# A change to a kernel

A Trainium2 kernel in raw Bass. Each change is traced through the code before it is run; then its result is given, and at the end why.

## The inputs

From the reference program:

~~~python
D_MODEL = 1024
BATCH = 1
SEQ = 1024
DEPTH = 1
HEAD_DIM = 64
DSA_HEADS = 8
IDX_HEADS = 8
IDX_DIM = 64
TOPK_MAX = 256
SWA_HEADS = 8
SWA_KV_HEADS = 2
WINDOW = 128
BLOCK = 128
MEM_TOKENS = 256
MEM_HEADS = 4
MEM_HEAD_DIM = D_MODEL // MEM_HEADS
D_MIX = (DSA_HEADS + SWA_HEADS) * HEAD_DIM
D_FF = 4 * D_MODEL
ROPE_THETA = 10000.0
LN_EPS = 1e-5
DEEPNORM_ALPHA = (2.0 * DEPTH) ** 0.25
DEEPNORM_BETA = (8.0 * DEPTH) ** -0.25
IN_SIZES = (DSA_HEADS * HEAD_DIM, HEAD_DIM, HEAD_DIM,
            IDX_HEADS * IDX_DIM, IDX_DIM, IDX_HEADS,
            SWA_HEADS * HEAD_DIM, SWA_KV_HEADS * HEAD_DIM, SWA_KV_HEADS * HEAD_DIM)
IN_COLS = sum(IN_SIZES)
kernel_name = "hymba_dsa_swa_sink_deepnorm_layer"
_drawn_inputs = setup_inputs
def setup_inputs(seed: int = 0) -> dict:
    key = jax.random.key(seed)
    ks = jax.random.split(key, 20)
    f32 = jnp.float32
    n = lambda k, shape, s: jax.random.normal(k, shape, f32) * s
    x = n(ks[0], (BATCH, SEQ, D_MODEL), 1.0)
    mem = n(ks[1], (BATCH, MEM_TOKENS, D_MODEL), 1.0)
    positions = jnp.broadcast_to(jnp.arange(SEQ, dtype=jnp.int32)[None, :], (BATCH, SEQ))
    return {
        "x": x,
        "mem": mem,
        "positions": positions,
        "w_in": n(ks[2], (DEPTH, D_MODEL, IN_COLS), D_MODEL ** -0.5),
        "b_in": n(ks[3], (DEPTH, IN_COLS), 0.01),
        "swa_sinks": n(ks[4], (DEPTH, SWA_HEADS), 0.5),
        "w_o": n(ks[5], (DEPTH, D_MIX, D_MODEL), D_MIX ** -0.5 * DEEPNORM_BETA),
        "ln1_g": 1.0 + n(ks[6], (DEPTH, D_MODEL), 0.02),
        "ln1_b": n(ks[7], (DEPTH, D_MODEL), 0.02),
        "wq_mem": n(ks[8], (DEPTH, D_MODEL, D_MODEL), D_MODEL ** -0.5),
        "wk_mem": n(ks[9], (DEPTH, D_MODEL, D_MODEL), D_MODEL ** -0.5),
        "wv_mem": n(ks[10], (DEPTH, D_MODEL, D_MODEL), D_MODEL ** -0.5),
        "wo_mem": n(ks[11], (DEPTH, D_MODEL, D_MODEL), D_MODEL ** -0.5 * DEEPNORM_BETA),
        "ln2_g": 1.0 + n(ks[12], (DEPTH, D_MODEL), 0.02),
        "ln2_b": n(ks[13], (DEPTH, D_MODEL), 0.02),
        "w_up": n(ks[14], (DEPTH, D_MODEL, D_FF), D_MODEL ** -0.5 * DEEPNORM_BETA),
        "w_down": n(ks[15], (DEPTH, D_FF, D_MODEL), D_FF ** -0.5 * DEEPNORM_BETA),
        "ln3_g": 1.0 + n(ks[16], (DEPTH, D_MODEL), 0.02),
        "ln3_b": n(ks[17], (DEPTH, D_MODEL), 0.02),
    }
def setup_inputs(seed=0):
    import zlib
    import numpy as np
    out = dict(_drawn_inputs(seed))
    spreads = {}
    factors = {'b_in': 8.0,
     'swa_sinks': 8.0,
     'ln1_g': 2.723,
     'ln1_b': 2.851,
     'ln2_g': 7.972,
     'ln2_b': 7.419,
     'ln3_g': 8.168,
     'ln3_b': 8.213}
    for name, (base, spread) in spreads.items():
        noise = np.random.default_rng([zlib.crc32(name.encode()), seed]).standard_normal(out[name].shape)
        drawn = base * np.exp(spread * noise) if base else spread * noise
        out[name] = __import__('jax').numpy.asarray(drawn.astype(out[name].dtype))
    for name, factor in factors.items():
        out[name] = (out[name] * factor).astype(out[name].dtype)
    return out
~~~

## The kernel

This version passes the check below. Parts that the changes do not touch are left out, as marked.

~~~python
import numpy as np
import concourse.bass as bass
from concourse import mybir
from concourse.alu_op_type import AluOpType as ALU
from contextlib import ExitStack
# ... lines 6 to 11 stand in the diff
SEQ = 1024
D = 1024
FF = 4096
HEAD = 64
HEADS = 8
MEM = 256
MEM_HEADS = 4
MEM_HEAD = D // MEM_HEADS
TOPK = 256
NT = SEQ // P
NK = D // P
HALF = 512
ALPHA = 2.0 ** 0.25
LN_EPS = 1e-5
SCALE = HEAD ** -0.5
# ... lines 27 to 33 stand in the diff
C_V, C_K, C_IQ, C_DQ, C_SQ = 0, 1, 2, 4, 6
C_MEM = 8
C_MIX = C_MEM + 4 * MEM_HEADS
C_G = C_MIX + 4
C_U = C_G + 4
C_MLP = C_U + 4
# ... lines 40 to 49 left out
    for j, what in enumerate(("dkik", "sk")):
        units += [(C_K, j, (what, 0), hf) for hf in range(2)]
    for chunk, what in ((C_IQ, "iq"), (C_DQ, "dq"), (C_SQ, "sq")):
# ... lines 53 to 55 left out
ROPE = rope_units()
N_ROPE_FIRST = 4 + 8
BIAS_COLUMN = {("dkik", 0): 0, ("sk", 0): 1}
# ... lines 59 to 62 left out
HEAD_ROW = {"keys": 0, "iq": 2 * P, "D": 6 * P, "S": 10 * P}
IDX = [(i, h) for i in range(FIRST_TOPK_TILE, NT) for h in range(HEADS)]
ATT = [("S", i, h) for i in range(NT) for h in range(HEADS)]
ATT += [("D", i, h) for i in range(NT) for h in range(HEADS)]
def keys_of(unit):
    kind, i, _ = unit
    if kind == "D":
        return 0, i + 1
    return (i - 1, 2) if i else (0, 1)
# ... lines 72 to 78 stand in the diff
L_DOWN = L_GEMM + 3 * 2 * NT
T_ROT = 0
T_ATT = []
_n = T_ROT + len(ROPE)
for _u in ATT:
    T_ATT.append(_n)
# ... lines 85 to 90 stand in the diff
        last[c] = ("A", A_ROPE + r)
    for h in range(MEM_HEADS):
        for what, use in enumerate((0, 1, 5, 9)):
            last[C_MEM + 4 * h + what] = ("A", A_MEM + 10 * h + use)
# ... lines 95 to 106 left out
def build_layer(nc, a):
    def place(name, shape, dtype, kb):
        return nc.alloc_sbuf_tensor_at(name, shape, dtype, offset=base + int(kb * 1024))
    base = (nc.sbuf_base + 63) // 64 * 64
    ctx = ExitStack()
    with ctx:
        def sem(name):
            return ctx.enter_context(nc.semaphore(name))
# ... lines 115 to 130 left out
        roped = [place(f"roped{s}", [P, HALF], F32, 156 + 2 * s) for s in range(2)]
        score, at = {}, 160.0
        for i in range(FIRST_TOPK_TILE, NT):
            score[i] = place(f"score{i}", [P, (i + 1) * P], F32, at)
# ... lines 135 to 141 stand in the diff
        b_v = place("b_v", [P, V_COLS], F32, 120)
        act_hi = place("act_hi", [P, NT, NK, P], F32R, 112)
        act_lo = place("act_lo", [P, NT, NK, P], F32R, 144)
        v_all = place("v_all", [P, NT, V_COLS], F32, 176.5)
# ... lines 146 to 149 left out
        prob = [place(f"prob{s}", [P, SEQ], F32, 183 + 4 * s) for s in range(2)]
        kv_hi = [place(f"kv_hi{s}", [P, 2, MEM], F32R, 191 + 4 * s) for s in range(2)]
        kv_lo = [place(f"kv_lo{s}", [P, 2, MEM], F32R, 193 + 4 * s) for s in range(2)]
        stage_out = [place(f"stage_out{s}", [P, HALF], F32, 199 + 2 * s) for s in range(2)]
# ... lines 154 to 162 stand in the diff
        x_res = [place(f"x_res{s}", [P, HALF], F32, 200.5 + 2 * s) for s in range(2)]
        p_work = [place(f"p_work{s}", [P, HALF], F32, 200.5 + 2 * s) for s in range(2)]
        hid_hi = [place(f"hid_hi{s}", [P, 2, HALF], F32R, 176.5 + 8 * s) for s in range(2)]
        hid_lo = [place(f"hid_lo{s}", [P, 2, HALF], F32R, 180.5 + 8 * s) for s in range(2)]
# ... lines 167 to 188 left out
        ring_l = [ctx.enter_context(nc.psum_tensor(f"ring_l{s}", [P, 2 * HALF], F32)) for s in range(2)]
        ring_t = [ctx.enter_context(nc.psum_tensor(f"ring_t{s}", [P, HALF], F32)) for s in range(2)]
        ring_a = [ctx.enter_context(nc.psum_tensor(f"ring_a{s}", [P, HALF], F32)) for s in range(2)]
        l_full, l_free = sems("l_full", 2), sems("l_free", 2)
        t_full, t_free = sems("t_full", 2), sems("t_free", 2)
        a_full, a_free = sems("a_full", 2), sems("a_free", 2)
        def freed(eng, sem2, n):
            if n >= 2:
                eng.wait_ge(sem2[n % 2], n // 2)
        def filled(eng, sem2, n):
            eng.wait_ge(sem2[n % 2], n // 2 + 1)
        def emptied(eng, sem2, n):
            eng.wait_ge(sem2[n % 2], n // 2 + 1)
        def chunk_used(eng, c):
            if c == C_V:
                eng.wait_ge(v_full, NT)
# ... lines 205 to 213 stand in the diff
                  ring_l[1][:, 0:HALF], ring_l[1][:, HALF:]]
        v_full = sem("v_full")
        v_done = sem("v_done")
        q_rounded = sem("q_rounded")
        q_split = sem("q_split")
        qk_stored = sems("qk_stored", 2)
        keys_in = sem("keys_in")
        q_in = sems("q_in", 3)
        consts_in = sem("consts_in")
        pos_in = sem("pos_in")
        mem_in = sem("mem_in")
        x_in = sems("x_in", NK)
        x_hi_done = sem("x_hi_done")
        x_lo_done = sem("x_lo_done")
        mem_hi_done = sem("mem_hi_done")
        mem_lo_done = sem("mem_lo_done")
        raw_in = sems("raw_in", 2)
        w_rounded = sem("w_rounded")
        w_ready = sem("w_ready")
        trig_steps = sem("trig_steps")
        trig_done = sem("trig_done")
        rope_done = sem("rope_done")
        relu_done = sem("relu_done")
        dve_step = sem("dve_step")
        kv_hi_done = sem("kv_hi_done")
        staged = sem("staged")
# ... lines 240 to 245 stand in the diff
        x_res_in = sems("x_res_in", 2)
        gb_in = sem("gb_in")
        bn_done = sem("bn_done")
        std_done = sem("std_done")
        ln_done = sem("ln_done")
        mem_bias_done = sem("mem_bias_done")
        mem_prob_done = sem("mem_prob_done")
        sq_done = sem("sq_done")
        hid_hi_done = sem("hid_hi_done")
        hid_ready = sem("hid_ready")
        out_done = sem("out_done")
        qk_dram = nc.dram_tensor("qk_dram", [2, 14 * P, SEQ], F32, kind="Internal").ap()
        g_dram = nc.dram_tensor("g_dram", [NK, P, D], F32, kind="Internal").ap()
        u_dram = nc.dram_tensor("u_dram", [NK, P, D], F32, kind="Internal").ap()
# ... lines 260 to 266 left out
        def source_of(c):
# ... lines 268 to 279 left out
            f, what = divmod(c - C_MLP, 2)
# ... lines 281 to 283 left out
        def _(sp):
            def load_gb(n):
                sp.dma_start(gamma[:], a["gamma"][n].partition_broadcast(P)).then_inc(gb_in, 16)
                sp.dma_start(beta[:], a["beta"][n].partition_broadcast(P)).then_inc(gb_in, 16)
            def load_queries(j):
                if j < NT - FIRST_TOPK_TILE:
                    row, i = HEAD_ROW["iq"], FIRST_TOPK_TILE + j
                    units = N_ROPE_FIRST
                else:
                    kind, i, _ = ATT[(j - (NT - FIRST_TOPK_TILE)) * HEADS]
                    row = HEAD_ROW[kind]
                    units = len(ROPE)
                for s in range(2):
                    sp.wait_ge(qk_stored[s], 32 * (units // 2))
                if j >= 3:
                    filled(sp, l_full, (j - 3) * HEADS + HEADS - 1)
                for part in range(2):
# ... lines 301 to 306 stand in the diff
                for j in range(4):
                    for part, key in enumerate((key_hi[j], key_lo[j])):
                        for half in range(2):
                            sp.dma_start(key[half * HEAD:(half + 1) * HEAD, :].bitcast(F32),
                                         qk_dram[part, j * HEAD:(j + 1) * HEAD, :]).then_inc(keys_in, 16)
            sp.dma_start(pos_i[:], a["positions"].partition_broadcast(P)).then_inc(pos_in, 16)
            sp.dma_start(inv_freq[:], a["inv_freq"]).then_inc(pos_in, 16)
            sp.dma_start(raw[0][:, 0:columns_of(0)], source_of(0)).then_inc(raw_in[0], 16)
            for k in range(NK):
                sp.dma_start(x_raw[k][:], a["x_t"][k]).then_inc(x_in[k], 16)
            sp.dma_start(b_v[:], a["bias_v"].partition_broadcast(P)).then_inc(consts_in, 16)
            sp.dma_start(sinks[:], a["sinks"].partition_broadcast(P)).then_inc(consts_in, 16)
# ... lines 319 to 342 stand in the diff
                    load_gb(1)
                if c == C_MLP + 2:
                    sp.wait_ge(ln_done, 2 * NT)
                    load_gb(2)
                sp.wait_ge(w_ready, c - 1)
                dst = raw[c % 2][:, 0:columns_of(c)]
                if C_G <= c < C_MLP:
                    dst = dst.rearrange("p (k n) -> p k n", k=4)
                sp.dma_start(dst, source_of(c)).then_inc(raw_in[c % 2], 16)
            for t in range(NT):
                sp.wait_ge(ln_done, 2 * NT + t + 1)
                sp.dma_start(a["out"][t], h_buf[:, t, :]).then_inc(out_done, 16)
            sp.wait_ge(out_done, 16 * NT)
        @block.gpsimd
        def _(pool):
            for c in range(N_CHUNKS):
                s, n = slot_of(c), columns_of(c)
                pool.wait_ge(raw_in[c % 2], 16 * (c // 2 + 1))
# ... lines 361 to 367 stand in the diff
                    .then_inc(w_rounded, 1)
                pool.wait_ge(w_rounded, c + 1)
                pool.tensor_tensor(w_lo[s][:, 0:n], raw[c % 2][:, 0:n], w_hi[s][:, 0:n].bitcast(F32),
                                   ALU.subtract).then_inc(w_ready, 1)
        @block.tensor
        def _(pe):
            def exact(dst, parts, first=True, final=True):
                for n, (lh, ll, rh, rl) in enumerate(parts):
                    pe.matmul(dst, lh, rh, start=(first and n == 0), stop=False)
                    pe.matmul(dst, lh, rl, start=False, stop=False)
                    last = pe.matmul(dst, ll, rh, start=False, stop=(final and n == len(parts) - 1))
                return last
            def parts_of(c, k):
                s, n = slot_of(c), columns_of(c)
                return [w[s][:, 0:n].rearrange("p (k n) -> p k n", k=k) for w in (w_hi, w_lo)]
            pe.wait_ge(w_ready, C_V + 1)
            wh, wl = parts_of(C_V, NK)
            for k in range(NK):
                pe.wait_ge(x_lo_done, k + 1)
                for t in range(NT):
                    tok = slice(t * P, (t + 1) * P)
                    mm = exact(v_bank[t][:, 0:V_COLS], [(x_hi[:, k, tok], x_lo[:, k, tok], wh[:, k, :], wl[:, k, :])],
# ... lines 390 to 419 left out
            def split_scores(dst, q, key, k0, width):
                for lo in range(0, width, HALF):
                    hi = min(lo + HALF, width)
                    pe.matmul(dst[:, lo:hi], q, key_hi[key][:, k0 + lo:k0 + hi], start=True, stop=False)
                    mm = pe.matmul(dst[:, lo:hi], q, key_lo[key][:, k0 + lo:k0 + hi], start=False, stop=True)
                return mm
            def index_scores(n):
                i, h = IDX[n]
                j = n // HEADS
                pe.wait_ge(keys_in, 16 * 16)
                pe.wait_ge(q_in[j % 3], 32 * (j // 3 + 1))
# ... lines 431 to 480 stand in the diff
                nk = keys_of(ATT[n])[1]
                pe.wait_ge(prob_done, n + 1)
                for g in range((nk + 3) // 4):
                    m = T_ATT[n] + g
                    freed(pe, t_free, m)
                    for j in range(4 * g, min(4 * g + 4, nk)):
                        mm = pe.transpose(ring_t[m % 2][:, (j % 4) * P:(j % 4 + 1) * P],
                                          prob[n % 2][:, j * P:(j + 1) * P], ident[:])
                    mm.then_inc(t_full[m % 2], 1)
# ... lines 490 to 506 stand in the diff
                    for j in range(4):
                        mm = pe.transpose(ring_t[(n + g) % 2][:, j * P:(j + 1) * P],
# ... lines 509 to 516 stand in the diff
                if stage == 1:
                    pe.wait_ge(mem_prob_done, NT + t + 1)
                    turn_tile(n, lambda k: p_store[:, t, k * P:(k + 1) * P] if k < 4
# ... lines 520 to 527 left out
            def product(g):
# ... lines 529 to 534 left out
                for kh in range(2):
                    wh, wl = parts_of(c + kh, 4)
                    mm = exact(ring_l[n % 2][:, 0:HALF],
# ... lines 538 to 541 left out
            def up(u):
# ... lines 543 to 548 left out
                for j in range(2):
                    n = A_UP + 2 * u + j
                    freed(pe, a_free, n)
                    col = slice(j * P, (j + 1) * P)
# ... lines 553 to 556 left out
            def down(u):
                f = u // 2
                wh, wl = parts_of(C_MLP + 2 * f + 1, 2)
                pe.wait_ge(w_ready, C_MLP + 2 * f + 2)
                pe.wait_ge(hid_ready, 2 * u + 2)
                for tt in range(4):
# ... lines 563 to 565 left out
                    for half in range(2):
                        col = slice(half * HALF, (half + 1) * HALF)
                        mm = exact(ring_l[n % 2][:, col],
                                   [(hid_hi[u % 2][:, j, tok], hid_lo[u % 2][:, j, tok],
                                     wh[:, j, col], wl[:, j, col]) for j in range(2)])
                    mm.then_inc(l_full[n % 2], 1)
            project_and_rotate(0, N_ROPE_FIRST)
# ... lines 573 to 581 stand in the diff
                if 0 <= n - 2 < len(ATT):
# ... lines 583 to 588 stand in the diff
                product(g)
                if g + 2 < NT:
                    turn_o(g + 2)
# ... lines 592 to 601 left out
        def _(act):
# ... lines 603 to 642 left out
            for n in range(len(IDX)):
                width = (IDX[n][0] + 1) * P
# ... lines 645 to 647 left out
            evacuate(N_ROPE_FIRST, len(ROPE))
            act.wait_ge(mem_in, 16)
            act.activation(mem_hi[:], mem_raw[:], ACT.Copy).then_inc(mem_hi_done, 1)
# ... lines 651 to 677 stand in the diff
                if n >= 2:
                    filled(act, t_full, T_ATT[n - 1] - 1)
                act.activation(prob[n % 2][:, 0:width], logit[n % 2][:, 0:width], ACT.Exp, scale=-1.0,
                               bias=neg_max[:, n:n + 1], accum_out=sums[:, n:n + 1]).then_inc(prob_done, 1)
            def move_probs(n):
                nk = keys_of(ATT[n])[1]
                if n >= 2:
                    multiplied(act, n - 2)
                for g in range((nk + 3) // 4):
                    m = T_ATT[n] + g
                    filled(act, t_full, m)
                    w = min(4, nk - 4 * g) * P
                    act.activation(prob_t[n % 2][:, g * HALF:g * HALF + w], ring_t[m % 2][:, 0:w],
                                   ACT.Copy).then_inc(t_free[m % 2], 1)
            def exp_sinks(tile):
# ... lines 693 to 698 stand in the diff
                    move_probs(n - 2)
                last = n - 3
                if last % HEADS == HEADS - 1 and 0 <= last and ATT[last][0] == "S":
                    exp_sinks(last // HEADS)
# ... lines 703 to 707 left out
            def load_x(g):
# ... lines 709 to 711 left out
                act.dma_start(x_res[g % 2][:], a["x"][t][:, ch * HALF:(ch + 1) * HALF])\
                    .then_inc(x_res_in[g % 2], 16)
            def root(n):
# ... lines 715 to 721 stand in the diff
            round_groups(T_O + 2, 1)
            for g in range(N_GEMM):
                stage, ch, t = g // (2 * NT), g // NT % 2, g % NT
                if stage == 1:
                    dst = p_store[:, t, :] if ch == 0 else p_work[t % 2][:]
# ... lines 727 to 730 left out
                    for hh in range(2):
                        col = slice(hh * MEM, (hh + 1) * MEM)
                        e = act.activation(dst[:, col], ring_l[n % 2][:, col], ACT.Exp, scale=MEM_SCALE,
                                           bias=mem_bias[g % 2][:, hh:hh + 1],
                                           accum_out=mem_sum[g % 2][:, hh:hh + 1])
# ... lines 736 to 772 left out
        def _(dve):
            steps = [0]
            def chain(ins):
                steps[0] += 1
                ins.then_inc(dve_step, 1)
                dve.wait_ge(dve_step, steps[0])
            def then(ins):
                steps[0] += 1
                ins.then_inc(dve_step, 1)
                return steps[0]
# ... lines 783 to 836 left out
            def index_sum(n):
                i, h = IDX[n]
                width = (i + 1) * P
                dve.wait_ge(relu_done, n + 1)
                src, w = ring_l[n % 2][:, 0:width], v_all[:, i, h:h + 1]
                if h == 0:
                    dve.wait_ge(v_done, NT)
                    dve.tensor_scalar(score[i][:], src, w, None, ALU.mult).then_inc(l_free[n % 2], 1)
                else:
                    emptied(dve, l_free, n - 1)
                    dve.scalar_tensor_tensor(out=score[i][:], in0=src, scalar=w, in1=score[i][:],
                                             op0=ALU.mult, op1=ALU.add).then_inc(l_free[n % 2], 1)
                if h == HEADS - 1:
                    emptied(dve, l_free, n)
                    chain(dve.tensor_scalar(score[i][:], score[i][:], IDX_SCALE, None, ALU.mult))
# ... lines 852 to 885 stand in the diff
            rotate_and_split(N_ROPE_FIRST, len(ROPE), 3.0)
# ... lines 887 to 899 stand in the diff
                    select_until(i)
                width = keys_of(ATT[n])[1] * P
                if kind == "S":
# ... lines 903 to 911 left out
                dve.tensor_tensor_reduce(logit[n % 2][:, 0:width], ring_l[m % 2][:, 0:width], mask,
                                         -SCALE, start, ALU.add, ALU.min, neg_max[:, n:n + 1])\
                    .then_inc(l_free[m % 2], 1)
# ... lines 915 to 940 stand in the diff
                last = n - 2
                if last >= 0 and last % HEADS == HEADS - 1 and last < NT * HEADS:
                    add_sinks(last // HEADS)
# ... lines 944 to 951 stand in the diff
                    dve.tensor_tensor(act_lo[:, t, 4 * g:4 * g + 4, :], ring_t[(n + g) % 2][:],
                                      act_hi[:, t, 4 * g:4 * g + 4, :].bitcast(F32), ALU.subtract)\
                        .then_inc(t_free[(n + g) % 2], 1)
            def moments(n, t):
                for half in range(2):
                    c = then(dve.bn_stats(bn[n % 2][:, half, :], h_buf[:, t, half * HALF:(half + 1) * HALF]))
                dve.wait_ge(dve_step, c)
                dve.bn_aggr(mean_var[n % 2][:], bn[n % 2][:]).then_inc(bn_done, 1)
            def norm(n, t):
# ... lines 961 to 963 left out
                c1 = then(dve.tensor_scalar(var_eps[:], mean_var[n % 2][:, 1:2], LN_EPS, None, ALU.add))
# ... lines 965 to 1125 left out
~~~

## The check

Each version is built for the chip and then run in the instruction-level simulator with its race detector on. The run must end, and the outputs must be finite and agree with the reference within bounds. A version can fail by a data race, a semaphore race, a deadlock, NaN or inf, wrong values, a read of memory that it has not written, or a refusal by the build. The simulator fills memory that was never written with NaN and refuses most reads of bytes that still belong to an earlier tile.

## Change 1, to the kernel above

~~~diff
--- before.py
+++ after.py
@@ -6,6 +6,8 @@
 F32 = mybir.dt.float32
 F32R = mybir.dt.float32r
 I32 = mybir.dt.int32
+U8 = mybir.dt.uint8
+U16 = mybir.dt.uint16
 ACT = mybir.ActivationFunctionType
 AX = mybir.AxisListType
 P = 128
@@ -27,7 +29,6 @@
 MEM_SCALE = MEM_HEAD ** -0.5
 IDX_SCALE = (HEAD ** -0.5) * (HEADS ** -0.5)
 MASKED = -1.0e30
-TAKEN = -3.0e38
 FIRST_TOPK_TILE = TOPK // P
 V_COLS = HEADS + HEAD + 2 * HEAD
 CHUNK = 2048
@@ -72,7 +73,7 @@
 A_ROPE = 0
 A_MEM = A_ROPE + len(ROPE)
 A_ATT = A_MEM + 10 * MEM_HEADS
-A_UP = A_ATT + 2 * NT
+A_UP = A_ATT + NT
 L_IDX = 0
 L_ATT = L_IDX + len(IDX)
 L_GEMM = L_ATT + len(ATT)
@@ -85,6 +86,13 @@
     _n += (keys_of(_u)[1] + 3) // 4
 T_O = _n
 T_STAGE = T_O + 2 * NT
+def mem_step(n):
+    first, count = 8, 10 * MEM_HEADS
+    spread = NT * HEADS - first
+    for use in range(count):
+        if first + use * spread // count == n:
+            return use
+    return None
 def last_uses():
     last = {}
     for r, (c, _, _, _) in enumerate(ROPE):
@@ -135,7 +143,7 @@
             at += (i + 1) * P * 4 / 1024
         x_raw = [place(f"x_raw{k}", [P, SEQ], F32, (128 if k < 4 else 160) + 4 * (k % 4))
                  for k in range(NK)]
-        mem_raw = place("mem_raw", [P, NK, MEM], F32, 48)
+        mem_raw = place("mem_raw", [P, NK, MEM], F32, 72)
         pos_i = place("pos_i", [P, SEQ], I32, 144)
         angle = place("angle", [P, SEQ], F32, 112)
         turns = place("turns", [P, SEQ], F32, 116)
@@ -154,9 +162,21 @@
         q_hi = [place(f"q_hi{s}", [P, HALF], F32R, 199 + 2 * s) for s in range(2)]
         neg_max = place("neg_max", [P, len(ATT)], F32, 203)
         sums = place("sums", [P, len(ATT)], F32, 203.5)
-        m8 = [place(f"m8_{s}", [P, 8], F32, 204 + s / 16) for s in range(2)]
-        sink_exp = place("sink_exp", [P, HEADS], F32, 204.125)
-        inv_sum = place("inv_sum", [P, HEADS], F32, 204.1875)
+        sink_exp = place("sink_exp", [P, HEADS], F32, 204)
+        inv_sum = place("inv_sum", [P, HEADS], F32, 204.03125)
+        N_SEL = NT - FIRST_TOPK_TILE
+        count = place("count", [P, N_SEL], F32, 204.0625)
+        minus_rank = place("minus_rank", [P, N_SEL], F32, 204.09375)
+        sign = place("sign", [P, N_SEL], F32, 204.125)
+        trial = place("trial", [P, N_SEL], I32, 204.15625)
+        trial_next = place("trial_next", [P, N_SEL], I32, 204.1875)
+        refused = place("refused", [P, N_SEL], I32, 204.21875)
+        negative = place("negative", [P, N_SEL], F32, 204.25)
+        threshold = place("threshold", [P, N_SEL], F32, 204.28125)
+        ties = place("ties", [P, N_SEL], F32, 204.3125)
+        unread = [[place(f"unread{e}_{s}", [P, SEQ], U8, (197, 156)[e] + s) for s in range(2)] for e in range(2)]
+        is_tie = unread[1][0]
+        tie_rank = place("tie_rank", [P, SEQ], U16, 158)
         p_store = place("p_store", [P, NT, HALF], F32, 176.5)
         gamma = place("gamma", [P, D], F32, 192.5)
         beta = place("beta", [P, D], F32, 196.5)
@@ -205,9 +225,20 @@
                 return
             ring, n = LAST_USE[c]
             filled(eng, a_full if ring == "A" else l_full, n)
+        swa_out = [ring_l[s][:, HALF:] for s in range(2)]
+        def attended(eng, tile):
+            if tile < NT:
+                eng.wait_ge(swa_full, tile + 1)
+            else:
+                filled(eng, a_full, A_ATT + tile - NT)
+        def normalised(eng, tile):
+            if tile < NT:
+                eng.wait_ge(swa_free, tile + 1)
+            else:
+                emptied(eng, a_free, A_ATT + tile - NT)
         def multiplied(eng, n):
             if n % HEADS == HEADS - 1:
-                filled(eng, a_full, A_ATT + n // HEADS)
+                attended(eng, n // HEADS)
             else:
                 eng.wait_ge(pv_done, n // HEADS * (HEADS - 1) + n % HEADS + 1)
         v_bank = [ring_a[0], ring_a[1], ring_t[0], ring_t[1], ring_l[0][:, 0:HALF], ring_l[0][:, HALF:],
@@ -240,6 +271,8 @@
         stored = sems("stored", 2)
         prob_done = sem("prob_done")
         pv_done = sem("pv_done")
+        swa_full = sem("swa_full")
+        swa_free = sem("swa_free")
         sink_sum = sem("sink_sum")
         sink_done = sem("sink_done")
         hi_done = sem("hi_done")
@@ -301,6 +334,11 @@
                     sp.dma_start(q_tile[j % 3][part * HEAD:(part + 1) * HEAD, :, :].bitcast(F32),
                                  qk_dram[part, row:row + HEADS * HEAD, i * P:(i + 1) * P]
                                  .rearrange("(h d) t -> d h t", d=HEAD)).then_inc(q_in[j % 3], 16)
+            def mem_unit(c):
+                if c >= C_MIX:
+                    return 2 * NT * HEADS
+                use = 10 * ((c - C_MEM) // 4) + (0, 1, 5, 9)[(c - C_MEM) % 4]
+                return next(n for n in range(NT * HEADS) if mem_step(n) == use)
             def load_keys():
                 for s in range(2):
                     sp.wait_ge(qk_stored[s], 32 * 2)
@@ -319,24 +357,26 @@
             for name, tile in CONSTS:
                 sp.dma_start(tile[:], a[name]).then_inc(consts_in, 16)
             sp.dma_start(raw[1][:], source_of(1)).then_inc(raw_in[1], 16)
+            att_loaded = 3
             for c in range(2, N_CHUNKS):
                 if c == C_SQ:
                     load_keys()
                     for j in range(NT - FIRST_TOPK_TILE):
                         load_queries(j)
-                if c == C_MEM:
+                if c == C_MEM + 2:
                     chunk_used(sp, C_MEM - 1)
                     sp.dma_start(mem_raw[:], a["mem_t"]).then_inc(mem_in, 16)
                     for j in range(3):
                         load_queries(NT - FIRST_TOPK_TILE + j)
-                if c == C_MIX + 2:
-                    for j in range(3, 2 * NT):
-                        load_queries(NT - FIRST_TOPK_TILE + j)
+                if c > C_MEM + 2:
+                    while att_loaded < min(2 * NT, 3 + (mem_unit(c - 3) - 1) // HEADS):
+                        load_queries(NT - FIRST_TOPK_TILE + att_loaded)
+                        att_loaded += 1
                 if c == C_MIX + 2:
                     chunk_used(sp, C_MIX - 1)
                     for s in range(2):
                         sp.wait_ge(stored[s], 16 * 4 * MEM_HEADS)
-                    filled(sp, a_full, A_ATT + 2 * NT - 1)
+                    attended(sp, 2 * NT - 1)
                     load_gb(0)
                 if c == C_U + 1:
                     sp.wait_ge(ln_done, NT)
@@ -361,7 +401,7 @@
                 if 2 <= c < C_MIX + 2:
                     chunk_used(pool, c - 2)
                 elif C_MIX + 2 <= c < C_MIX + 4:
-                    filled(pool, a_full, A_ATT + 2 * NT - 1)
+                    attended(pool, 2 * NT - 1)
                 elif c >= C_MIX + 4:
                     chunk_used(pool, c - 4)
                 pool.tensor_scalar(w_hi[s][:, 0:n], raw[c % 2][:, 0:n], 1.0, 1.0, ALU.mult, ALU.mult)\
@@ -431,50 +471,49 @@
                 freed(pe, l_free, L_IDX + n)
                 split_scores(ring_l[n % 2], q_tile[j % 3][:, h, :], 1, 0, (i + 1) * P)\
                     .then_inc(l_full[n % 2], 1)
-            def memory_head(h):
+            def memory_product(use):
+                h, what = divmod(use, 10)
                 n = A_MEM + 10 * h
-                for kv in range(2):
-                    pe.wait_ge(w_ready, C_MEM + 4 * h + kv + 1)
-                    freed(pe, a_free, n + kv)
-                    wh, wl = parts_of(C_MEM + 4 * h + kv, NK)
+                m = n + what
+                if use == 0:
+                    pe.wait_ge(mem_lo_done, 1)
+                pe.wait_ge(w_ready, C_MEM + 4 * h + (what if what < 2 else 2 + (what - 2) // 4) + 1)
+                freed(pe, a_free, m)
+                dst = ring_a[m % 2]
+                if what < 2:
+                    wh, wl = parts_of(C_MEM + 4 * h + what, NK)
                     for j in range(2):
                         col = slice(j * P, (j + 1) * P)
-                        mm = exact(ring_a[(n + kv) % 2][:, j * MEM:(j + 1) * MEM],
+                        mm = exact(dst[:, j * MEM:(j + 1) * MEM],
                                    [(wh[:, k, col], wl[:, k, col], mem_hi[:, k, :], mem_lo[:, k, :])
                                     for k in range(NK)])
-                    mm.then_inc(a_full[(n + kv) % 2], 1)
-                for use in range(4):
-                    m = n + 2 + use
-                    pe.wait_ge(w_ready, C_MEM + 4 * h + 3)
+                elif what < 6:
                     emptied(pe, a_free, n)
-                    freed(pe, a_free, m)
                     wh, wl = parts_of(C_MEM + 4 * h + 2, 2)
                     for j in range(2):
-                        col = slice((2 * use + j) * P, (2 * use + j + 1) * P)
-                        mm = exact(ring_a[m % 2][:, j * MEM:(j + 1) * MEM],
+                        col = slice((2 * (what - 2) + j) * P, (2 * (what - 2) + j + 1) * P)
+                        mm = exact(dst[:, j * MEM:(j + 1) * MEM],
                                    [(wh[:, k, col], wl[:, k, col], kv_hi[0][:, k, :], kv_lo[0][:, k, :])
                                     for k in range(2)])
-                    mm.then_inc(a_full[m % 2], 1)
-                for use in range(4):
-                    m = n + 6 + use
-                    mt, half = divmod(use, 2)
-                    pe.wait_ge(w_ready, C_MEM + 4 * h + 4)
+                else:
                     emptied(pe, a_free, n + 1)
-                    freed(pe, a_free, m)
                     wh, wl = parts_of(C_MEM + 4 * h + 3, 2)
+                    mt, half = divmod(what - 6, 2)
                     row = slice(mt * P, (mt + 1) * P)
                     col = slice(half * HALF, (half + 1) * HALF)
-                    exact(ring_a[m % 2][:], [(kv_hi[1][:, k, row], kv_lo[1][:, k, row],
-                                              wh[:, k, col], wl[:, k, col]) for k in range(2)])\
-                        .then_inc(a_full[m % 2], 1)
+                    mm = exact(dst[:], [(kv_hi[1][:, k, row], kv_lo[1][:, k, row], wh[:, k, col], wl[:, k, col])
+                                        for k in range(2)])
+                mm.then_inc(a_full[m % 2], 1)
             def scores(n):
                 kind, i, h = ATT[n]
                 k0, nk = keys_of(ATT[n])
                 key = 0 if kind == "D" else 2 + h // (HEADS // 2)
                 j = NT - FIRST_TOPK_TILE + n // HEADS
                 pe.wait_ge(q_in[j % 3], 32 * (j // 3 + 1))
-                freed(pe, l_free, L_ATT + n)
                 m = L_ATT + n
+                freed(pe, l_free, m)
+                if kind == "D":
+                    normalised(pe, NT - 1)
                 split_scores(ring_l[m % 2], q_tile[j % 3][:, h, :], key, k0 * P, nk * P)\
                     .then_inc(l_full[m % 2], 1)
             def turn_probs(n):
@@ -490,17 +529,23 @@
             def times_values(n):
                 kind, i, h = ATT[n]
                 k0, nk = keys_of(ATT[n])
-                m = A_ATT + n // HEADS
-                if h == 0:
-                    freed(pe, a_free, m)
+                if kind == "S":
+                    dst, done = swa_out[i % 2], swa_full
+                    if h == 0 and i >= 2:
+                        normalised(pe, i - 2)
+                else:
+                    m = A_ATT + i
+                    dst, done = ring_a[m % 2], a_full[m % 2]
+                    if h == 0:
+                        freed(pe, a_free, m)
                 for g in range((nk + 3) // 4):
                     emptied(pe, t_free, T_ATT[n] + g)
                 v0 = HEADS if kind == "D" else HEADS + HEAD + HEAD * (h // (HEADS // 2))
                 for j in range(nk):
-                    mm = pe.matmul(ring_a[m % 2][:, h * HEAD:(h + 1) * HEAD],
+                    mm = pe.matmul(dst[:, h * HEAD:(h + 1) * HEAD],
                                    prob_t[n % 2][:, j * P:(j + 1) * P],
                                    v_all[:, k0 + j, v0:v0 + HEAD], start=(j == 0), stop=(j == nk - 1))
-                mm.then_inc(a_full[m % 2] if h == HEADS - 1 else pv_done, 1)
+                mm.then_inc(done if h == HEADS - 1 else pv_done, 1)
             def turn_tile(n, block_of):
                 for g in range(2):
                     freed(pe, t_free, n + g)
@@ -509,8 +554,8 @@
                                           block_of(4 * g + j), ident[:])
                     mm.then_inc(t_full[(n + g) % 2], 1)
             def turn_o(t):
-                emptied(pe, a_free, A_ATT + t)
-                emptied(pe, a_free, A_ATT + NT + t)
+                normalised(pe, t)
+                normalised(pe, NT + t)
                 turn_tile(T_O + 2 * t, lambda k: h_buf[:, t, k * P:(k + 1) * P])
             def turn_result(stage, t):
                 n = T_STAGE + 2 * (stage * NT + t)
@@ -573,9 +618,6 @@
             for n in range(len(IDX)):
                 index_scores(n)
             project_and_rotate(N_ROPE_FIRST, len(ROPE))
-            pe.wait_ge(mem_lo_done, 1)
-            for h in range(MEM_HEADS):
-                memory_head(h)
             for n in range(len(ATT) + 3):
                 if n < len(ATT):
                     scores(n)
@@ -583,6 +625,8 @@
                     turn_probs(n - 2)
                 if 0 <= n - 3 < len(ATT):
                     times_values(n - 3)
+                if mem_step(n) is not None:
+                    memory_product(mem_step(n))
             turn_o(0)
             turn_o(1)
             for g in range(N_GEMM):
@@ -651,27 +695,29 @@
             act.wait_ge(rope_done, len(ROPE))
             for s in range(2):
                 act.wait_ge(qk_stored[s], 16 * len(ROPE))
-            for h in range(MEM_HEADS):
-                n = A_MEM + 10 * h
-                for kv in range(2):
-                    filled(act, a_full, n + kv)
-                    act.activation(kv_hi[kv][:], ring_a[(n + kv) % 2][:], ACT.Copy).then_inc(kv_hi_done, 1)
-                for use in range(8):
-                    m = n + 2 + use
-                    e = 8 * h + use
-                    filled(act, a_full, m)
-                    if e >= 2:
-                        act.wait_ge(stored[e % 2], 16 * (e // 2))
-                    act.activation(stage_out[e % 2][:], ring_a[m % 2][:], ACT.Copy).then_inc(a_free[m % 2], 1)
-                    emptied(act, a_free, m)
-                    if use < 4:
-                        dst = g_dram[2 * use:2 * use + 2, :, h * MEM:(h + 1) * MEM].rearrange("k p n -> p k n")
-                        src = stage_out[e % 2][:].rearrange("p (k n) -> p k n", k=2)
-                    else:
-                        mt, half = divmod(use - 4, 2)
-                        dst = u_dram[2 * h + mt, :, half * HALF:(half + 1) * HALF]
-                        src = stage_out[e % 2][:]
-                    act.dma_start(dst, src).then_inc(stored[e % 2], 16)
+            def move_memory(use):
+                h, what = divmod(use, 10)
+                m = A_MEM + use
+                filled(act, a_full, m)
+                if what < 2:
+                    if h:
+                        filled(act, a_full, m - 10 + 4)
+                    act.activation(kv_hi[what][:], ring_a[m % 2][:], ACT.Copy).then_inc(kv_hi_done, 1)
+                    return
+                e = 8 * h + what - 2
+                if e >= 2:
+                    act.wait_ge(stored[e % 2], 16 * (e // 2))
+                act.activation(stage_out[e % 2][:], ring_a[m % 2][:], ACT.Copy).then_inc(a_free[m % 2], 1)
+                emptied(act, a_free, m)
+                if what < 6:
+                    k = 2 * (what - 2)
+                    dst = g_dram[k:k + 2, :, h * MEM:(h + 1) * MEM].rearrange("k p n -> p k n")
+                    src = stage_out[e % 2][:].rearrange("p (k n) -> p k n", k=2)
+                else:
+                    mt, half = divmod(what - 6, 2)
+                    dst = u_dram[2 * h + mt, :, half * HALF:(half + 1) * HALF]
+                    src = stage_out[e % 2][:]
+                act.dma_start(dst, src).then_inc(stored[e % 2], 16)
             def exp_unit(n):
                 width = keys_of(ATT[n])[1] * P
                 emptied(act, l_free, L_ATT + n)
@@ -693,6 +739,8 @@
                 act.wait_ge(sink_sum, tile + 1)
                 act.activation(sink_exp[:], sink_exp[:], ACT.Exp).then_inc(sink_done, 1)
             for n in range(len(ATT) + 2):
+                if mem_step(n - 1) is not None:
+                    move_memory(mem_step(n - 1))
                 if 0 <= n - 1 < len(ATT):
                     exp_unit(n - 1)
                 if 0 <= n - 2:
@@ -715,7 +763,7 @@
                 act.wait_ge(bn_done, n + 1)
                 act.activation(std[n % 2][:], mean_var[n % 2][:, 1:2], ACT.Sqrt, bias=eps[:])\
                     .then_inc(std_done, 1)
-            emptied(act, a_free, A_ATT + 2 * NT - 1)
+            normalised(act, 2 * NT - 1)
             load_x(0)
             load_x(1)
             round_groups(T_O, 0)
@@ -852,34 +900,111 @@
                     own = slice(i * P, width)
                     chain(dve.tensor_tensor(score[i][:, own], score[i][:, own], causal[:, P:2 * P], ALU.add))
             def select_keys():
-                for pair in ((2, 3), (4, 5), (6, 7)):
-                    cost = sum(2 * (0.07 + (i + 1) * P / 960.0) for i in pair)
-                    taken = [0, 0]
-                    for _ in range(TOPK // 8):
-                        top = [0, 0]
-                        for s, i in enumerate(pair):
-                            dve.wait_ge(dve_step, max(taken[s], 1))
-                            top[s] = then(dve.max(m8[s][:], score[i][:]))
-                        for s, i in enumerate(pair):
-                            dve.wait_ge(dve_step, top[s])
-                            taken[s] = then(dve.match_replace(score[i][:], m8[s][:], score[i][:], TAKEN))
-                        yield cost, None
-                    for s, i in enumerate(pair):
-                        dve.wait_ge(dve_step, taken[s])
-                        chain(dve.tensor_scalar(score[i][:], score[i][:], TAKEN / 2, MASKED,
-                                                ALU.is_gt, ALU.mult))
-                        yield 0.6, i
+                groups = [(0, 4), (4, N_SEL)]
+                written = []
+                def tally(c, compare, limit, start):
+                    if len(written) >= 2:
+                        dve.wait_ge(dve_step, written[-2])
+                    i = FIRST_TOPK_TILE + c
+                    width = (i + 1) * P
+                    dst = unread[place_now[0]][len(written) % 2][:, 0:width]
+                    written.append(then(dve.tensor_scalar(dst, score[i][:], limit, start, compare, ALU.add,
+                                                          accum_out=count[:, c:c + 1])))
+                    return 0.19 + width / 937.0
+                for c in range(N_SEL):
+                    yield tally(c, ALU.is_ge, 0.0, None), None
+                dve.wait_ge(dve_step, written[-1])
+                chain(dve.tensor_scalar(negative[:], count[:], float(TOPK), None, ALU.is_lt))
+                last = then(dve.tensor_scalar(sign[:], negative[:], -2.0, 1.0, ALU.mult, ALU.add))
+                for c in range(N_SEL):
+                    width = (FIRST_TOPK_TILE + c + 1) * P
+                    ranked = then(dve.tensor_scalar(minus_rank[:, c:c + 1], negative[:, c:c + 1],
+                                                    float(2 * TOPK - 1 - width), -float(TOPK),
+                                                    ALU.mult, ALU.add))
+                dve.wait_ge(dve_step, last)
+                for c in range(N_SEL):
+                    i = FIRST_TOPK_TILE + c
+                    last = then(dve.tensor_scalar(score[i][:], score[i][:], sign[:, c:c + 1], None, ALU.mult))
+                    yield 0.06 + (i + 1) * P / 1700.0, None
+                dve.wait_ge(dve_step, last)
+                top = 30
+                c1 = then(dve.memset(trial[:], 1 << top))
+                dve.memset(trial_next[:], 3 << (top - 1)).then_inc(dve_step, 1)
+                steps[0] += 1
+                dve.wait_ge(dve_step, steps[0])
+                small = []
+                def take_back(g, k):
+                    lo, hi = groups[g]
+                    counted = written[-1]
+                    def find():
+                        dve.wait_ge(dve_step, counted)
+                        found[g] = then(dve.tensor_scalar(refused[:, lo:hi], count[:, lo:hi], 0.0,
+                                                          float(1 << k), ALU.is_lt, ALU.mult))
+                    def apply():
+                        dve.wait_ge(dve_step, found[g])
+                        src = trial_next if k else trial
+                        ready[g] = then(dve.tensor_tensor(trial[:, lo:hi], refused[:, lo:hi], src[:, lo:hi],
+                                                          ALU.bitwise_xor))
+                    def prepare():
+                        if k >= 2:
+                            dve.wait_ge(dve_step, ready[g])
+                            then(dve.tensor_scalar(trial_next[:, lo:hi], trial[:, lo:hi], 1 << (k - 2), None,
+                                                   ALU.bitwise_xor))
+                    return [find, apply, prepare]
+                found, ready = [0, 0], [steps[0], steps[0]]
+                for k in range(top, -1, -1):
+                    for g, (lo, hi) in enumerate(groups):
+                        dve.wait_ge(dve_step, ready[g])
+                        for n, c in enumerate(range(lo, hi)):
+                            cost = tally(c, ALU.is_ge, trial[:, c:c + 1].bitcast(F32), minus_rank[:, c:c + 1])
+                            yield cost, None
+                            if small:
+                                small.pop(0)()
+                            if n == hi - lo - 1:
+                                for step in small:
+                                    step()
+                        small = take_back(g, k)
+                for step in small:
+                    step()
+                dve.wait_ge(dve_step, steps[0])
+                chain(dve.tensor_tensor(threshold[:], sign[:], trial[:].bitcast(F32), ALU.mult))
+                for c in range(N_SEL):
+                    i = FIRST_TOPK_TILE + c
+                    width = (i + 1) * P
+                    col = slice(c, c + 1)
+                    limit, rank, tie = threshold[:, col], tie_rank[:, 0:width], is_tie[:, 0:width]
+                    chain(dve.tensor_scalar(score[i][:], score[i][:], sign[:, col], None, ALU.mult))
+                    yield width / 1700.0, None
+                    cost = tally(c, ALU.is_gt, limit, None)
+                    dve.wait_ge(dve_step, written[-1])
+                    chain(dve.tensor_scalar(ties[:, col], count[:, col], -1.0, float(TOPK), ALU.mult, ALU.add))
+                    yield cost + 0.3, None
+                    chain(dve.tensor_scalar(tie, score[i][:], limit, None, ALU.is_equal))
+                    yield width / 1700.0, None
+                    chain(dve.tensor_tensor_scan(rank, tie, tie, 0.0, ALU.add, ALU.bypass))
+                    yield width / 900.0, None
+                    chain(dve.scalar_tensor_tensor(out=tie, in0=rank, scalar=ties[:, col], in1=tie,
+                                                   op0=ALU.is_gt, op1=ALU.mult))
+                    yield width / 900.0, None
+                    chain(dve.scalar_tensor_tensor(out=score[i][:], in0=score[i][:], scalar=limit, in1=tie,
+                                                   op0=ALU.is_lt, op1=ALU.max))
+                    yield width / 900.0, None
+                    chain(dve.tensor_scalar(score[i][:], score[i][:], MASKED, None, ALU.mult))
+                    yield width / 1700.0, i
+            place_now = [0]
             selection = select_keys()
             selected = set(range(FIRST_TOPK_TILE))
             def select_for(us):
-                while us > 0:
+                while us > 0 and len(selected) < NT:
                     cost, tile = next(selection, (1e9, None))
                     us -= cost
                     if tile is not None:
                         selected.add(tile)
             def select_until(i):
                 while i not in selected:
-                    selected.add(next(selection)[1])
+                    tile = next(selection)[1]
+                    if tile is not None:
+                        selected.add(tile)
             rotate_and_split(0, N_ROPE_FIRST, 0)
             for n in range(len(IDX)):
                 index_sum(n)
@@ -887,13 +1012,17 @@
             dve.wait_ge(mem_hi_done, 1)
             dve.tensor_tensor(mem_lo[:], mem_raw[:], mem_hi[:].bitcast(F32), ALU.subtract)\
                 .then_inc(mem_lo_done, 1)
-            for h in range(MEM_HEADS):
-                for kv in range(2):
-                    n = A_MEM + 10 * h + kv
+            for s in range(2):
+                dve.wait_ge(qk_stored[s], 16 * len(ROPE))
+            dve.wait_ge(dve_step, steps[0])
+            place_now[0] = 1
+            def split_memory(use):
+                h, kv = divmod(use, 10)
+                if kv < 2:
+                    m = A_MEM + use
                     dve.wait_ge(kv_hi_done, 2 * h + kv + 1)
-                    dve.tensor_tensor(kv_lo[kv][:], ring_a[n % 2][:], kv_hi[kv][:].bitcast(F32),
-                                      ALU.subtract).then_inc(a_free[n % 2], 1)
-                    select_for(3 if kv == 0 else 20)
+                    dve.tensor_tensor(kv_lo[kv][:], ring_a[m % 2][:], kv_hi[kv][:].bitcast(F32),
+                                      ALU.subtract).then_inc(a_free[m % 2], 1)
             def mask_logits(n):
                 kind, i, h = ATT[n]
                 if kind == "D":
@@ -915,26 +1044,30 @@
             def add_sinks(tile):
                 emptied(dve, l_free, L_ATT + tile * HEADS + HEADS - 1)
                 if tile:
-                    emptied(dve, a_free, A_ATT + tile - 1)
+                    normalised(dve, tile - 1)
                 dve.tensor_tensor(sink_exp[:], neg_max[:, tile * HEADS:(tile + 1) * HEADS], sinks[:],
                                   ALU.add).then_inc(sink_sum, 1)
             def normalise(tile):
-                m = A_ATT + tile
+                if tile < NT:
+                    src, free = swa_out[tile % 2], swa_free
+                else:
+                    m = A_ATT + tile - NT
+                    src, free = ring_a[m % 2][:], a_free[m % 2]
                 total = sums[:, tile * HEADS:(tile + 1) * HEADS]
                 dve.wait_ge(prob_done, (tile + 1) * HEADS)
                 if tile:
-                    emptied(dve, a_free, m - 1)
+                    normalised(dve, tile - 1)
                 if tile < NT:
                     dve.wait_ge(sink_done, tile + 1)
                     chain(dve.tensor_tensor(total, total, sink_exp[:], ALU.add))
                 chain(dve.reciprocal(inv_sum[:], total))
-                filled(dve, a_full, m)
+                attended(dve, tile)
                 col = HEADS * HEAD if tile < NT else 0
                 dve.tensor_tensor(h_buf[:, tile % NT, col:col + HEADS * HEAD]
                                   .rearrange("p (h d) -> p h d", h=HEADS),
-                                  ring_a[m % 2][:].rearrange("p (h d) -> p h d", h=HEADS),
+                                  src.rearrange("p (h d) -> p h d", h=HEADS),
                                   inv_sum[:].rearrange("p (h o) -> p h o", o=1)
-                                  .to_broadcast([P, HEADS, HEAD]), ALU.mult).then_inc(a_free[m % 2], 1)
+                                  .to_broadcast([P, HEADS, HEAD]), ALU.mult).then_inc(free, 1)
             for n in range(len(ATT) + 4):
                 if n < len(ATT):
                     mask_logits(n)
@@ -944,8 +1077,12 @@
                 last = n - 4
                 if last >= 0 and last % HEADS == HEADS - 1:
                     normalise(last // HEADS)
+                if mem_step(n - 1) is not None:
+                    split_memory(mem_step(n - 1))
                 if n < NT * HEADS:
-                    select_for(1.0)
+                    select_for(2.2)
+                else:
+                    select_for(1.2)
             def low_groups(n, t, count):
                 for g in range(2):
                     dve.wait_ge(hi_done, count + g + 1)
~~~

### Trace

1. Hunks in order.
 - Header: adds `U8`, `U16`; drops `TAKEN`.
 - Counters: `A_UP = A_ATT + NT`; adds `mem_step`.
 - SBUF: `mem_raw` moves from 48 to 72 KiB; small selection tiles at 204.x; `unread` at 197 and 156; `tie_rank` at 158.
 - Helpers: `swa_out` (upper bank of each `ring_l`), `attended`, `normalised`; `multiplied` is rewritten.
 - Semaphores: adds `swa_full`, `swa_free`.
 - SP: adds `mem_unit`; the query tiles and `mem_raw` load at new chunks; the wait at `C_MIX + 2` becomes `attended`.
 - Pool: the same wait becomes `attended`.
 - PE: `memory_product` replaces `memory_head`; `scores` has a wait for "D"; `times_values` writes `swa_out` for "S"; the memory work is interleaved.
 - ACT: `move_memory` is interleaved.
 - DVE: threshold search by bits replaces max/match_replace; `split_memory`, `normalise` and the loop change.

2. Constants. `NT = 8`, `HEADS = 8`, `FIRST_TOPK_TILE = 2`, `N_SEL = 6`. `IDX` has 48 units, so `L_ATT = 48`. `ATT` has 64 "S" units (n = 0..63), then 64 "D" units (n = 64..127). `mem_step`: step 8 + use*56//40, giving 8, 9, 10, 12, 13, 15, ..., 62 for use 39. The spacing is at least 1, so no step holds two uses.

3. Small tiles. Six 4-byte values are 24 bytes on a 32-byte pitch: 204.0625, 204.09375, ..., 204.3125. `sink_exp` takes 32 bytes at 204 and `inv_sum` starts at 204.03125. No overlap. `unread[0]` covers 197 to 199, which is `kv_lo[1]` (193 + 4, 2 KiB). Can a tally overwrite live kv data? `place_now[0] = 1` comes after `dve.wait_ge(dve_step, steps[0])` and before any `split_memory`, so the first `kv_lo` write follows the tallies. `unread[1]` and `tie_rank` lie in 156..160, the `roped` tiles; the DVE wait on `qk_stored[s], 16 * len(ROPE)` covers the stores. These close. What lies at 72 KiB is in omitted lines.

4. Selection operands. The scalars `trial[...].bitcast(F32)` and `minus_rank` are both F32, as the Trainium skill's VectorE page requires of two [P, 1] scalars. `refused` is 0 or 2^k, exact in fp32; the xor works on raw bits. The initial `3 << 29` fits in int32. Whether the builder accepts the U8 output with `accum_out`, or the U16 scan, is not shown by the printed lines. Every tally waits `written[-2]` before reusing its `unread` slot; `take_back` waits the last tally of its group. Sound as far as visible.

5. `swa_out` banks. "S" scores are at most 256 columns wide, within `ring_l[s][:, 0:HALF]`; `swa_out` is the other bank. First write is `times_values(0)` at PE n = 3, after `scores(0)` and `scores(1)` have waited for index units 46 and 47 to be freed. Tile 2 waits `normalised(pe, 0)`, that is `swa_free >= 1`. At PE n = 19 (h = 0 of tile 2), DVE needs to have run `normalise(0)` at its n = 11, after `mask_logits(11)`, whose scores PE issued already. No cycle there.

6. Memory work. PE n = 8 gives use 0, n = 9 use 1, n = 10 use 2. Use 2 waits `emptied(pe, a_free, n)`, met by DVE `split_memory(0)` at DVE n = 9, after `mask_logits(9)`, whose scores were issued at PE n = 9. ACT `move_memory(0)` runs at ACT n = 9 and feeds `kv_hi_done`. Can head 1 overwrite `kv_hi[0]` too early? ACT has earlier waited `filled` for use 5 in `move_memory(5)`, the last reader. That closes. `kv_hi[1]` is likewise covered by use 9.

7. The new wait in `scores`. For "D": `normalised(pe, NT - 1)`, which is `eng.wait_ge(swa_free, 8)`. It protects the upper bank before wide scores. Who supplies the eighth increment? Only `normalise(7)`, through `src, free = swa_out[tile % 2], swa_free`, and before its multiply it executes `attended(dve, 7)`, which is `wait_ge(swa_full, 8)`. The eighth `swa_full` increment comes from `times_values(63)`: `mm.then_inc(done if h == HEADS - 1 else pv_done, 1)`.

8. When does PE issue `times_values(63)`? The loop is `scores(n)`, `turn_probs(n - 2)`, `times_values(n - 3)`, `memory_product`. At n = 63: `scores(63)`, `turn_probs(61)`, `times_values(60)`. At n = 64: `scores(64)` is ("D", 0, 0) and waits `swa_free >= 8` first. `times_values(61)` would follow in this same trip, 62 at n = 65, and 63 at n = 66. All three stand behind the blocked wait in PE's stream. So `swa_full` stays at 7, `swa_free` at no more than 7, and PE never proceeds. Can anything else raise `swa_free`? `normalise` for tile < 8 is the sole visible incrementer, once each. The wait closes a cycle PE → DVE → PE.

9. Can DVE slip past by another route? At DVE n = 64 `mask_logits(64)` needs the scores PE has not issued, so DVE stops even before `normalise(7)` (DVE n = 67). Either way nothing frees PE.

10. SP, checked separately. At c = 26 (`C_MIX + 2`) the while loop uses `mem_unit(23)`: use 39, unit 62. The bound is min(16, 3 + 61 // 8) = 10, so tiles 0..9 are loaded. Next, in the same trip, `attended(sp, 15)` waits for the last "D" tile, which needs query tiles 10..15. Their loads would come at c = 27, where `mem_unit(24)` gives 128. This is a second cycle, SP against PE, independent of the first.

11. SP earlier trips: at c = 11, `mem_unit(8)` is unit 8, bound 3 + 0 = 3, nothing more loaded. At c = 12, `mem_unit(9)` is 9, bound 4, so tile 3 loads after l_full of "S" unit 7, which PE reaches without it. In general the loaded tile waits for units at most n - 2. No cycle before c = 26.

12. Weighing. The step 8 cycle is certain on every schedule, met at the first "D" unit; step 10 adds another certain hang. Left uncertain are builder acceptance of the narrow-output tallies and the unseen tenant of 72 KiB, either of which could show up first. The forecast is a deadlock with PE waiting for `swa_free >= 8`.

Verdict before the run: it deadlocks (chance of passing: 2 in 100).

### Result

The version deadlocked.

~~~text
DeadlockException: Deadlock detected!
simulate(): machine quiescent with 10 timeline(s) still parked — deadlock:
  Core 0: DVE waits for PE, PE waits for DVE.
  Core 0: DVE is stuck at I-13725 (EventSemaphore, just before kernel.py:1041): l_full0 (Sem100) is 56 and must be >= 57. PE I-3635 (Matmult, kernel.py:464) would add 1, but comes 1 instruction after I-3634, where PE is stuck; 119 more instructions would add to it.
  Core 0: PE is stuck at I-3634 (Matmult, kernel.py:463): swa_free (Sem153) is 7 and must be >= 8. DVE I-13747 (TensorTensor, kernel.py:1066) would add 1, but comes 18 instructions after I-13725, where DVE is stuck.
  Core 0: ACT is stuck at I-10922 (Activation, kernel.py:736): t_full0 (Sem104) is 45 and must be >= 46. PE I-3639 (Matmult, kernel.py:526) would add 1, but comes 4 instructions after I-3634, where PE is stuck; 80 more instructions would add to it.
  Core 0: PL is stuck at I-617 (EventSemaphore, just before kernel.py:407): raw_in0 (Sem137) is 208 and must be >= 224. SP I-350 (DMACopy, kernel.py:391) would add 16, but comes 2 instructions after I-347, where SP is stuck; 20 more instructions would add to it.
  Core 0: SP is stuck at I-347 (DMACopy, kernel.py:319): a_full1 (Sem109) is 34 and must be >= 38. PE I-3845 (Matmult, kernel.py:545) would add 1, but comes 137 instructions after I-3634, where PE is stuck; 35 m
~~~

## Trying a fix

Steps 7 and 8 found it: PE stands at swa_free 7, needing 8. Only wide tiles touch the upper bank, so the wait belongs there. Step 10 is SP's a_full1, 34 of 38 (A_ATT + 7); the remaining queries must load before that wait.

~~~diff
--- before.py
+++ after.py
@@ -374,4 +374,7 @@
                         att_loaded += 1
                 if c == C_MIX + 2:
+                    while att_loaded < 2 * NT:
+                        load_queries(NT - FIRST_TOPK_TILE + att_loaded)
+                        att_loaded += 1
                     chunk_used(sp, C_MIX - 1)
                     for s in range(2):
@@ -513,5 +516,5 @@
                 m = L_ATT + n
                 freed(pe, l_free, m)
-                if kind == "D":
+                if nk > HALF // P:
                     normalised(pe, NT - 1)
                 split_scores(ring_l[m % 2], q_tile[j % 3][:, h, :], key, k0 * P, nk * P)\
~~~

The wait now first stands at unit 96, after times_values(63) in trip 66, while narrower D scores stay in the lower bank. SP loads tiles 10 to 15 before attended(sp, 15); the last load waits for unit 103 at the latest count of tile 12, or unit 111, both reachable without later chunks. The remaining risk is a fault in the selection values or in left-out GEMM lines that the hang hid. Chance of passing: 85 in 100.

The patched version passed the check.

The run confirms that both cycles are gone; the two hunks were tested only together, and the patched version was not run on a chip. The patch cures the fault: wide scores keep their wait, SP loads its queries first, and no part of the change is given up. The forecast's "or unit 111" is false: for tile 15, `(j - 3) * HEADS + HEADS - 1` is 151, and 151 less `L_ATT` 48 is unit 103.

## Why change 1 failed

The deciding rule comes from the code: an engine cannot pass a wait whose increment depends on its own later instructions. The same rule covers SP, whose `attended(sp, 2 * NT - 1)` stood before the query loads it depended on. Before the change the "S" results went to `ring_a`, so `freed` alone guarded `ring_l`, and SP loaded tiles 3 to 15 ahead of that wait. The semaphore waits would block a chip equally.

The trace in hindsight. Steps 7 and 8 decided it, and the message bears them out. Step 9's claim that DVE stops at `mask_logits(64)` holds as well. Step 10's second cycle recounts, and the message parks SP at the `attended` wait; the patched version no longer has it, though its hang alone was not run. The doubts of steps 3, 4 and 12 about the tenant at 72 KiB and the U8 and U16 operands rested on left-out lines or builder behaviour. This run got past the build, and the patched version keeps both, so they are settled for the check only.

To carry over. When a wait is added in a software-pipelined loop, find the trip in which the same engine issues the work that leads to the awaited increment, and check that this work stands before the wait in that engine's stream. When loads are moved to later loop trips, check the same for any wait that stands before the remaining loads.
